# A change to a kernel

A Trainium2 kernel in raw Bass. Each change is traced through the code before it is run; then its result is given, and at the end why.

## The inputs

From the reference program:

~~~python
D_MODEL = 2048
BATCH = 1
SEQ = 256
DEPTH = 1
RET_HEADS = 4
RET_HEAD_DIM = 256
RET_WIDTH = RET_HEADS * RET_HEAD_DIM
RET_CHUNK = 128
RET_ROPE_THETA = 10000.0
MOBA_HEADS = 8
MOBA_HEAD_DIM = 128
MOBA_WIDTH = MOBA_HEADS * MOBA_HEAD_DIM
MOBA_BLOCK = 256
MOBA_TOPK = 3
MOBA_Q_CHUNK = 64
ROPE_THETA = 500000.0
ROT_DIM = MOBA_HEAD_DIM // 4
D_FF = 5632
CONV_WIDTH = 3
EPS = 1e-6
IN_SIZES = (RET_WIDTH, RET_WIDTH, RET_WIDTH, RET_WIDTH,
            MOBA_WIDTH, MOBA_WIDTH, MOBA_WIDTH,
            D_MODEL, D_MODEL)
IN_TOTAL = sum(IN_SIZES)
BRANCH_WIDTH = 1024
N_BRANCH = 3
A_HEADS = 8
A_KV_HEADS = 2
A_HEAD_DIM = 128
A_WIDTH = A_HEADS * A_HEAD_DIM
IDX_HEADS = 16
IDX_DIM = 64
TOPK_MAX = 256
IDX_SCALE = (IDX_DIM ** -0.5) * (IDX_HEADS ** -0.5)
A_SCALE = A_HEAD_DIM ** -0.5
B_HEADS = 8
B_Q_RANK = 512
B_KV_RANK = 256
B_NOPE = 128
B_ROPE = 64
B_QK_DIM = B_NOPE + B_ROPE
B_V = 128
B_WIDTH = B_HEADS * B_V
B_SCALE = B_QK_DIM ** -0.5
ROPE_THETA_2 = 10000.0
def setup_inputs(seed=0):
    out = dict(first_inputs(seed))
    for name, value in second_inputs(seed + 1).items():
        if name != "x":
            out[name + "_2"] = value
    return out
def setup_inputs(seed=0):
    import zlib
    import numpy as np
    out = dict(_drawn_inputs(seed))
    spreads = {}
    factors = {'ret_norm_w': 3.061,
     'conv_b': 6.304,
     'norm_g_2': 5.932,
     'mem_norm_g_2': 8.0,
     'a_q_norm_g_2': 8.0,
     'a_k_norm_g_2': 8.0,
     'b_q_lat_norm_g_2': 8.0,
     'b_kv_lat_norm_g_2': 8.0,
     'b_q_norm_g_2': 8.0,
     'b_k_norm_g_2': 8.0,
     'c_q_norm_g_2': 8.0,
     'c_k_norm_g_2': 8.0}
    for name, (base, spread) in spreads.items():
        noise = np.random.default_rng([zlib.crc32(name.encode()), seed]).standard_normal(out[name].shape)
        drawn = base * np.exp(spread * noise) if base else spread * noise
        out[name] = __import__('jax').numpy.asarray(drawn.astype(out[name].dtype))
    for name, factor in factors.items():
        out[name] = (out[name] * factor).astype(out[name].dtype)
    return out
~~~

## The kernel

This version passes the check below. Parts that the changes do not touch are left out, as marked.

~~~python
from contextlib import ExitStack
import concourse.bass as bass
import numpy as np
from concourse import mybir
F32 = mybir.dt.float32
F32R = mybir.dt.float32r
I32 = mybir.dt.int32
ALU = mybir.AluOpType
ACT = mybir.ActivationFunctionType
AX_X = mybir.AxisListType.X
ds = bass.ds
P = 128
D = 2048
S = 256
T = S // P
FF = 5632
CH = 512
GK = 2
# ... lines 19 to 24 left out
W = 1024
NCH = D // CH
GD = KT // GK
GW = W // P // GK
# ... lines 29 to 49 left out
MOBA0, RET0, C0, A0, B0, HEADS = 0, 8, 12, 16, 24, 28
PAR = {}
# ... lines 52 to 62 left out
def make_constants():
# ... lines 64 to 72 left out
    for h in range(4):
        lg = np.log1p(-np.exp2(-5.0 - h))
        own = np.where(tri, np.exp(lg * np.maximum(i[:, None] - i[None, :], 0)), 0)
        across = np.exp(lg * (i[:, None] + 1.0)) * np.exp(lg * (P - 1.0 - i[None, :]))
        decay[:, h] = np.concatenate([own.T, across.T, own.T], 1) / 16.0
# ... lines 78 to 101 left out
class At:
    def __init__(self, base, i=0, per=0):
        self.base, self.i, self.per = base, i, per
    def count(self, k=0):
        return self.base + k + self.i * self.per if self.per else self.base + k
    def slot(self, k):
        return (self.base + k) % RING
    def turn(self, k):
        n = (self.base + k) // RING
        return n + self.i * (self.per // RING) if self.per else n
class Chain:
    def __init__(self, wait, sem):
        self.wait, self.sem, self.total, self.k, self.i, self.per = wait, sem, 0, 0, 0, 0
    def link(self, ins):
        self.k += 1
        ins.then_inc(self.sem, 1)
# ... lines 118 to 123 stand in the diff
def build(nc, x_in, mem_in, w_stream, params, final_w, pos_pack, constants, out):
    with ExitStack() as ctx:
        def sem(name):
            return ctx.enter_context(nc.semaphore(name))
        START = DMA_SCRATCH + P
# ... lines 129 to 133 left out
        def sb(name, shape, dt, at):
            return nc.alloc_sbuf_tensor_at(name, shape, dt, offset=at)
        KB = 1024
        at_x, at_ht, at_pa, at_pb, at_u2 = take(16 * KB), take(32 * KB), take(36 * KB), take(16 * KB), take(16 * KB)
        at_u0, at_u1 = take(16 * KB), take(16 * KB)
        X = sb("X", [P, T, D], F32, at_x)
        HT = sb("HT", [P, KT, 2, S], F32R, at_ht)
# ... lines 141 to 144 left out
        MEMR = sb("MEMR", [P, T, D], F32, at_pa + 16 * KB)
# ... lines 146 to 148 left out
        MERGED = {"merged1": sb("MERGED1", [P, T, D], F32, at_pb), "merged2": sb("MERGED2", [P, T, D], F32, at_pa + 20 * KB)}
        at_sgx = take(16 * KB)
# ... lines 151 to 153 left out
        U = [sb("U0", [P, 8, 2, S], F32R, at_u0), sb("U1", [P, 8, 2, S], F32R, at_u1),
             sb("U2", [P, 8, 2, S], F32R, at_u2)]
        ACTT = sb("ACTT", [P, FT, 2, S], F32R, at_u0)
        FINALW = sb("FINALW", [P, D], F32, at_u0 + 8 * KB)
        FU = sb("FU", [P, FT, S + 2], F32, at_u1)
        FC = sb("FC", [P, FT, S], F32, at_u1 + 4160)
        FY = sb("FY", [P, 2, S], F32, at_u1 + 4160 + 4 * KB)
        FA = sb("FA", [P, FT, S], F32, at_pa + 16 * KB)
        FP = sb("FP", [P, FT, S], F32, at_pa + 20 * KB)
        DECAY = sb("DECAY", [P, 4, CAUS], F32, at_u2 + 8 * KB)
# ... lines 164 to 167 left out
        LATT = sb("LATT", [P, 6, 2, S], F32R, at_sgx + 4 * KB)
        SG = {"merge_moba": sb("SG_MOBA", [P, T, CH], F32, at_u2), "merge_c": sb("SG_C", [P, T, CH], F32, at_u2 + 12 * KB),
              "merge_a": sb("SG_A", [P, T, CH], F32, at_pa + 12 * KB)}
        TMP = sb("TMP", [P, T, CH], F32, at_pa + 16 * KB)
        SQQ = sb("SQQ", [P, T, 1536], F32, at_x)
        SQK = sb("SQK", [P, T, 8, P], F32, at_pa + 12 * KB)
        QK = sb("QK", [P, 2, T, 256], F32, at_x)
        QKT = sb("QKT", [P, 2, 2, S], F32, at_x + 4 * KB)
        SC = sb("SC", [P, 512], F32, at_x + 8 * KB)
        PR = sb("PR", [P, 512], F32, at_x + 10 * KB)
        PT = sb("PT", [P, 512], F32, at_x + 12 * KB)
        OF = sb("OF", [P, T, 256], F32, at_x + 14 * KB)
        VH = sb("VH", [P, 2, T, P], F32, at_u2 + 14 * KB)
# ... lines 181 to 188 stand in the diff
        BPR = sb("BPR", [P, 2, CAUS], F32, at_sgx + 8 * KB)
        BPT = sb("BPT", [P, 2, CAUS], F32, at_sgx + 11 * KB)
        BOF = sb("BOF", [P, 2, T, P], F32, at_sgx + 14 * KB)
        DI = sb("DI", [P, 8, P], I32, at_x)
        OH = sb("OH", [P, 2, 8, P], F32R, at_x + 4 * KB)
        BE = sb("BE", [64, 8, P], F32, at_x + 12 * KB)
        RAW = sb("RAW", [P, RING, GK, CH], F32, take(16 * KB))
        WH = sb("WH", [P, RING, GK, CH], F32R, take(16 * KB))
        WL = sb("WL", [P, RING, GK, CH], F32R, take(16 * KB))
# ... lines 198 to 205 left out
        MSC = sb("MSC", [P, T, NCH], F32, take(32))
        MST = sb("MST", [P, 2, T, 8], F32, take(128))
# ... lines 208 to 212 left out
        assert cursor[0] <= nc.sbuf_usable_end
# ... lines 214 to 219 left out
        def par(name, k=0, n=1):
            o = k + PAR[name][0]
            return PARAM[:, ds(o, n)]
        def gate_chunk(col):
            return SGX[:, ds(col * T, T * CH)].rearrange("p (t n) -> p t n", t=T)
        ident = con("ident")
# ... lines 226 to 266 left out
        qk_fixed = sem("qk_fixed")
        qk_tr = sem("qk_tr")
        qkt_ready = sem("qkt_ready")
# ... lines 270 to 282 left out
        head_out = sem("head_out")
# ... lines 284 to 323 left out
        block = ctx.enter_context(nc.Block())
        MOBA = dict(d=[128], causal=True, dv=128, scale=128 ** -0.5, u=1)
        RET = dict(d=[128, 128], causal=True, dv=256, scale=None, u=0)
# ... lines 327 to 361 left out
        def _(pool):
# ... lines 363 to 365 left out
            ch = Chain(hold, pool_chain)
# ... lines 367 to 404 left out
            with pool.Fori(0, 4) as h:
# ... lines 406 to 408 left out
                for a in range(2):
# ... lines 410 to 418 left out
                    if a:
                        ins.then_inc(qk_fixed, 1)
# ... lines 421 to 440 left out
            with pool.Fori(0, 4) as h:
# ... lines 442 to 447 left out
                pool.tensor_tensor(f, f, MS[:, 0:4].unsqueeze(2).broadcast_to([P, 4, 256]), ALU.mult).then_inc(qk_fixed, 1)
            ch.leave(4)
            hold(prod_free, 2 + PROD0["b_proj"])
            hold(head_out, C0 + 4 + 1)
            link(pool.tensor_copy(QK[:, 1, :, 0:64], PAC[:, 7, :, IK]))
            pool.tensor_copy(QK[:, 1, :, 64:P], PAC[:, 7, :, IK]).then_inc(idx_fixed, 1)
            with pool.Fori(0, 2) as i:
# ... lines 455 to 469 left out
            with pool.Fori(0, 2) as kv:
                for r in range(4):
                    hold(qk_tr, At(A0 + r, kv, 4).count(1))
# ... lines 473 to 476 left out
                    pool.tensor_tensor(QK[:, 0, :, 0:P], q, MST[:, 0, :, ds(kv * 4 + r, 1)].broadcast_to([P, T, P]),
                                       ALU.mult).then_inc(qk_fixed, 1)
# ... lines 479 to 484 left out
            with pool.Fori(0, 4) as i:
                ch.enter(i, 1 + 1 + 5)
                hold(qk_tr, At(B0, i, 1).count(1))
# ... lines 488 to 490 left out
                pool.tensor_tensor(BN[:, 0].rearrange("p r t d -> p t r d"), q[:, :, :, 0:P],
                                   q_rms.broadcast_to([P, T, 2, P]), ALU.mult)
                pool.tensor_tensor(BR[:, 0], q[:, :, :, P:192], q_rms.broadcast_to([P, T, 2, 64]), ALU.mult)
                pool.tensor_tensor(BN[:, 1].rearrange("p r t d -> p t r d"), k[:, :, :, 0:P],
# ... lines 495 to 504 stand in the diff
            ch.leave(4)
        @block.tensor
        def _(pe):
            def group(g, j, body):
# ... lines 509 to 523 left out
            def product(g, n, j, nq, left, steps=None, before=None, cols=CH):
                pe.wait_ge(prod_free, n.count(1))
                for q in range(nq):
# ... lines 527 to 529 left out
                    if steps:
                        steps(j + q)
            def products(name, parts, i, steps=None, before=None):
                per = sum(nq for nq, _ in parts)
                j = 0
                for m, (nq, left) in enumerate(parts):
                    g, n = At(GROUP0[name], i, per), At(PROD0[name] + m, i, len(parts))
                    product(g, n, j, nq, left, (lambda p: steps(i, p)) if steps else None, before)
                    j += nq
            def product_loop(name, iters, parts, steps=None, first=0):
                with pe.Fori(first, iters) as i:
                    products(name, parts, i, steps)
            def straight(name, count, nq, left, steps=None, before=None):
                for m in range(count):
                    product(At(GROUP0[name]), At(PROD0[name] + m), m * nq, nq, left, steps, before)
            def transposes(name, src, ks):
                for k in ks:
# ... lines 547 to 549 left out
                    for t in range(T):
                        ins = pe.transpose(PS[:, 4 + at % 4, t * P:(t + 1) * P], src[:, t, k * P:(k + 1) * P], ident)
# ... lines 552 to 560 left out
            def head_transpose(br, H, parts):
                pe.wait_ge(qk_fixed, H.count(1))
                pe.wait_ge(head_out, H.count(1))
# ... lines 564 to 568 left out
                ins.then_inc(qk_tr, 1)
            def head_scores(br, H):
                pe.wait_ge(qkt_ready, H.count(1))
# ... lines 572 to 596 left out
            def moba_output(H, M, r):
                pe.wait_ge(v_copied, M.count(1))
                pe.wait_ge(head_out, H.count(1))
# ... lines 600 to 622 left out
            pe.sem_inc(qk_tr, 1)
# ... lines 624 to 658 left out
            def moba_step(i, p):
                for r in range(2):
                    H = At(MOBA0 + r, i, 2)
                    if p - 8 * r == 3:
                        pe.wait_ge(qk_tr, H.count(2))
                        pe.sem_inc(qkt_ready, 1)
# ... lines 665 to 687 left out
            pe.wait_ge(head_out, RET0 + 4 + 1)
            def up_steps(name, chunks_before):
                def steps(p):
                    if merged_tiles(p):
                        if name == "merged1":
                            pe.wait_ge(bias_copied, NBIAS + 1)
                        pe.wait_ge(merged_ready, chunks_before + p // GW)
                        transposes(name, MERGED[name], merged_tiles(p))
                return steps
            def out_steps(name, chunks_before):
                def steps(p):
# ... lines 699 to 706 left out
            steps, before = out_steps("merged1", 0)
# ... lines 708 to 790 left out
            def index_step(_, p):
                if p % 2 and p // 2 < PAIRS:
                    pe.wait_ge(idx_fixed, p // 2 + 2)
                    if p == 1:
                        for t in range(T):
                            pe.transpose(PS[:, 5, t * P:(t + 1) * P], QK[:, 1, t, 0:P], ident)
                    for t in range(T):
                        ins = pe.transpose(PS[:, 4, t * P:(t + 1) * P], QK[:, 0, t, 0:P], ident)
                    ins.then_inc(idx_tr, 1)
                elif p % 2 == 0 and 0 < p // 2 <= PAIRS:
# ... lines 801 to 808 left out
            products("b_proj", [(GD, HT)] * 3, 0, index_step)
# ... lines 810 to 819 left out
            products("gates_b0", [(GD, HT)], 0, latent_tiles)
            pe.wait_ge(tr_lo, TR["lat"] + 6)
            product_loop("merge_c", 2, [(GD, HT), (GW, U[0])] * 2, a_step)
# ... lines 823 to 827 left out
            def pair_transpose(H):
                pe.wait_ge(qk_fixed, H.count(1))
                pe.wait_ge(head_out, H.count(1))
                for a in range(2):
                    for r in range(2):
                        for t in range(T):
                            pe.transpose(PS[:, 4 + a, r * S + t * P:r * S + (t + 1) * P], BN[:, a, r, t, :], ident)
# ... lines 835 to 844 stand in the diff
                        pe.matmul(PS[:, 6 + r, cols[t]], BQT[:, r, t * P:(t + 1) * P], BQT[:, 2 + r, 0:(t + 1) * P],
                                  start=t == 0, stop=False, skip_group_check=True)
                for t in range(T):
                    for r in range(2):
                        d = slice(64 * r, 64 * r + 64)
                        ins = pe.matmul(PS[:, 6 + r, cols[t]], BQT[d, 4, t * P:(t + 1) * P], BQT[d, 5, 0:(t + 1) * P],
                                        start=False, stop=t == T - 1, skip_group_check=True)
                ins.then_inc(scores, 1)
            def pair_probs(H):
                pe.wait_ge(probs, H.count(1))
                for r in range(2):
                    for b in range(3):
                        ins = pe.transpose(PS[:, 4 + r, b * P:(b + 1) * P], BPR[:, r, b * P:(b + 1) * P], ident)
# ... lines 858 to 867 left out
            def pair_output(H):
                pe.wait_ge(o_rows, H.count(1))
                for r in range(2):
                    for t in range(T):
                        ins = pe.transpose(PS[:, 7, r * S + t * P:r * S + (t + 1) * P], BOF[:, r, t, :], ident)
# ... lines 873 to 890 stand in the diff
            steps, before = out_steps("merged2", NCH)
            straight("out2", NCH - 1, GD, HT, steps, before)
            g, n = At(GROUP0["out2"]), At(PROD0["out2"] + NCH - 1)
            pe.wait_ge(prod_free, n.count(1))
# ... lines 895 to 909 left out
        @block.scalar
        def _(act):
            ch = Chain(act.wait_ge, act_chain)
            link = ch.link
            def split(g, j):
                act.wait_ge(raw_landed[g.slot(j)], g.turn(j) * 16 + 16)
                if g.per or g.base + j >= RING:
                    act.wait_ge(group_used, g.count(j + 1 - RING))
                act.activation(WH[:, g.slot(j)], RAW[:, g.slot(j)], ACT.Copy).then_inc(hi_split, 1)
            def evacuate(n, end, dst):
                act.wait_ge(group_used, end)
                pair = 2 * (n.base % 2)
                act.activation(dst, PS[:, pair:pair + 2, :], ACT.Copy).then_inc(prod_free, 1)
            def evacuations(name, g, i, p, per_iter, dst, func=ACT.Copy, x_scale=False):
                if p % GD == GD - 1:
# ... lines 925 to 928 left out
                    o = dst(i * (per_iter * CH) + c * CH if n.per else c * CH)
# ... lines 930 to 933 left out
            def scaled_by_x(o, pair, func):
                for t in range(T):
                    ins = act.activation(o[:, t], PS[:, pair + t, :], func, scale=XR[:, t:t + 1])
# ... lines 937 to 954 left out
            def transposed(name, dst, ks, gain):
                for k in ks:
                    at = TR[name] + k
                    act.wait_ge(tr_done, at + 1)
                    act.activation(dst[:, k, 0, :], PS[:, 4 + at % 4, 0:S], ACT.Copy,
                                   scale=par(gain, k) if gain else 1.0).then_inc(tr_hi, 1)
            def head_transpose(br, H, gains, parts=2):
                act.wait_ge(qk_tr, H.count(2))
                for a in range(parts):
                    whole = len(set(br["d"])) == 1 and not gains
                    for c, n in enumerate([P] if whole else br["d"]):
                        w = S * len(br["d"]) if whole else S
                        dst = QKT[:, a].rearrange("p c s -> p (c s)")[0:n, c * S:c * S + w]
                        ins = act.activation(dst, PS[0:n, 4 + a, c * S:c * S + w], ACT.Copy,
                                             scale=par(gains[a], c) if gains and c < PAR[gains[a]][1] else 1.0)
                ins.then_inc(qkt_ready, 1)
# ... lines 971 to 976 left out
            def head_probs(br, H):
                act.wait_ge(pt_done, H.count(1))
                n = CAUS if br["causal"] else 512
                act.activation(PT[:, 0:n], PS[:, 7, 0:n], ACT.Copy).then_inc(pt_ready, 1)
            def head_output(br, H, h):
# ... lines 982 to 984 left out
                for c in range(nd):
                    dst = U[br["u"]][:, ds(h * nd + c, 1), 0, :]
                    ins = act.activation(dst, PS[:, bank:bank + 1, c * S:(c + 1) * S], ACT.Copy,
                                         scale=par("ret", h * nd + c) if br is RET else 1.0)
# ... lines 989 to 1008 left out
            act.activation(WH[:, 0, 0], RAW[:, 0, 0], ACT.Copy).then_inc(half_split, 1)
            act.activation(WH[:, 0, 1], RAW[:, 0, 1], ACT.Copy).then_inc(hi_split, 1)
# ... lines 1011 to 1017 left out
            for p in range(GD - 1, 2 * GD):
# ... lines 1019 to 1025 left out
                if p in (GD, GD + 1):
# ... lines 1027 to 1030 left out
                    ins = act.activation(JUNK[:, t, :], X[:, t, :], ACT.Square, scale=D ** -0.5, accum_out=XR[:, t:t + 1])
                    if t:
                        ins.then_inc(norm_ms, 1)
                if p in (GD + 3, 2 * GD - 1):
# ... lines 1035 to 1037 left out
                    scaled_by_x(MQKV[:, :, c * CH:(c + 1) * CH], 2 * c, ACT.Copy).then_inc(prod_free, 1)
            act.wait_ge(par_loaded, 16)
            act.activation(REL[:, 0, :], par("rel", 0, 32), ACT.Copy).then_inc(rel_hi, 1)
            act.wait_ge(ang_ready, 1)
            act.wait_ge(tables_loaded, 16)
            for a in range(2):
                act.activation(ROPE[:, 1, a], ANG[:, 0], ACT.Sin)
                ins = act.activation(ROPE[:, 0, a], ANG[:, 1], ACT.Sin, scale=-1.0, bias=con("hpi"))
            ins.then_inc(rope_ready, 1)
            project("moba_proj", 3, lambda c: MQKV[:, :, ds(c, CH)], first=1)
            def moba_step(i, p):
                for r in range(2):
                    st = head_steps(MOBA, At(MOBA0 + r, i, 2), At(r, i, 2), i * 2 + r, None, (None, 3, 6, 7))
                    if p - 8 * r in st:
                        st[p - 8 * r]()
# ... lines 1053 to 1062 stand in the diff
                        if steps:
                            steps(i, p)
                        b, r = p // (GD + GW), p % (GD + GW)
                        if r == GD - 1:
                            n = At(PROD0[name] + 2 * b, i, 2 * chunks)
                            act.wait_ge(group_used, g.count(p + 1))
                            act.wait_ge(prod_free, n.count(2))
                            pair = 2 * (n.base % 2)
                            if name == "merge_moba":
# ... lines 1072 to 1078 stand in the diff
                    head_transpose(RET, H, None)
                elif p == 7:
                    act.wait_ge(pv_done, H.count(1))
                    mean_squares([(PS[:, 4, t * 256:(t + 1) * 256], MS[:, t:t + 1]) for t in range(T)], 1 / 16.0, o_ms, JK[:])
                elif p == 10:
                    head_output(RET, H, i)
            act.wait_ge(head_out, RET0 + 1)
            act.dma_start(POSB[:], pos_pack[:, 0:POSN]).then_inc(pos_loaded, 16)
            merge("merge_moba", NCH, 1, 1, ret_step)
            def bias_step(i, p):
# ... lines 1089 to 1094 left out
                act.activation(BE[:].rearrange("p (b q) s -> p b (q s)", b=2), PS[0:64, 4:6, :], ACT.Copy).then_inc(bias_copied, 1)
                act.wait_ge(bias_copied, k.count(2))
                act.dma_start(bias_scratch[:, s % 3, ds(i * 16 + s // 3 * 8, 8), :], BE[:]).then_inc(bias_stored, 16)
            act.wait_ge(head_out, RET0 + 4 + 1)
            act.dma_start(MEMR[:], rows(mem_in)).then_inc(mem_loaded, 16)
            project("gates_ret", 2, gate_chunk, bias_step, func=ACT.Sigmoid)
            for p in range(NCH * GW):
# ... lines 1102 to 1104 left out
                if p % GW == 1:
                    cols = slice(p // GW * CH, (p // GW + 1) * CH)
                    act.dma_start(X[:, :, cols], rows(x_in)[:, :, cols]).then_inc(x_loaded, 16)
                transposed("merged1", HT, merged_tiles(p), None)
                if p == 3:
                    act.wait_ge(mem_loaded, 16)
                    for t in range(T):
                        ins = act.activation(JUNK[:, t, :], MEMR[:, t, :], ACT.Square, scale=D ** -0.5, accum_out=MS[:, t:t + 1])
                    ins.then_inc(norm_ms, 1)
            def chunk_squares(c):
# ... lines 1115 to 1117 left out
                for t in range(T):
                    ins = act.activation(JUNK[:, t, c * CH:(c + 1) * CH], X[:, t, c * CH:(c + 1) * CH], ACT.Square,
                                         scale=D ** -0.5, accum_out=MSC[:, t, c:c + 1])
                return ins
            for p in range(NCH * GD):
# ... lines 1123 to 1127 left out
                if 20 <= p < 28:
                    act.wait_ge(mem_turned, 16)
                    for k in (2 * p - 40, 2 * p - 39):
                        act.activation(MEMT[:, k, 0, :], MEMX[:, k], ACT.Copy,
                                       scale=par("mem", k)).then_inc(mem_hi, 1)
# ... lines 1133 to 1142 left out
            def up_copy(u, end, f, tile):
# ... lines 1144 to 1146 left out
                act.activation(FC[:, f, :], PS[:, 4 * (u.base % 2) + f, 0:S], ACT.Copy).then_inc(ffn_copied, 1)
# ... lines 1148 to 1150 left out
            def block_hi(blk, end):
# ... lines 1152 to 1154 left out
                act.activation(ACTT[:, :, 0, :], FP[:], ACT.Copy).then_inc(ffn_hi, 1)
# ... lines 1156 to 1186 left out
            for p in range(2 * GD):
# ... lines 1188 to 1192 left out
                if p in (4, 5):
                    act.wait_ge(x_done, p - 2)
                    ins = act.activation(PS[:, 4:8, :].rearrange("p b n -> p (b n)"), X[:, p - 4, :], ACT.Square,
                                         scale=D ** -0.5, accum_out=MST[:, 0, 0, p - 4:p - 3])
# ... lines 1197 to 1234 left out
            act.wait_ge(head_out, C0 + 4 + 1)
            squares = [(PAC[:, h // 4, t, h % 4 * P:(h % 4 + 1) * P], MST[:, 0, t, h:h + 1]) for h in range(8) for t in range(T)]
            squares += [(PAC[:, 2, t, h * P:(h + 1) * P], MST[:, 1, t, h:h + 1]) for h in range(2) for t in range(T)]
            def index_step(p):
                if p % 2 and p // 2 < PAIRS:
# ... lines 1240 to 1242 left out
                    act.activation(QKT[:, 0, 0, :], PS[:, 4, 0:S], ACT.Copy).then_inc(idx_ready, 1)
# ... lines 1244 to 1271 left out
            def gates_b(name, chunk, count, steps=None):
                for p in range(count * GD):
                    split(At(GROUP0[name]), p + RING)
                    evacuations(name, At(GROUP0[name]), 0, p, count, lambda c: gate_chunk(chunk * CH + c), ACT.Sigmoid)
                    if steps:
                        steps(p)
            def latent_steps(p):
                if p == 2:
                    act.activation(PB[:, :, PB_Z:PB_Z + W], PB[:, :, PB_Z:PB_Z + W], ACT.Silu).then_inc(gate_ready, 1)
                elif 3 <= p < 6:
# ... lines 1282 to 1288 left out
            merge("merge_c", 2, 2, 0, a_step)
            g0, n0 = GROUP0["b_up"], PROD0["b_up"]
            scale = 192 ** -0.5
            def square_q(c):
                act.wait_ge(prod_free, 2 + n0 + c + 1)
                cols = slice(c * CH, (c + 1) * CH)
                return act.activation(SQQ[:, :, cols], QB[:, :, cols], ACT.Square, scale=scale)
            def square_k(c):
                act.wait_ge(prod_free, 2 + n0 + 3 + c + 1)
                src = KVB[:, :, c * CH:(c + 1) * CH].rearrange("p t (h d) -> p t h d", h=2)[:, :, :, 0:P]
                return act.activation(SQK[:, :, 2 * c:2 * c + 2, :], src, ACT.Square, scale=scale)
            for p in range(10):
                split(At(g0), p + RING)
                if p == 0:
                    act.wait_ge(head_out, A0 + 8 + 1)
# ... lines 1304 to 1310 left out
                if p == 6:
                    square_q(2).then_inc(bq_sq, 1)
                if p > 6:
                    square_k(p - 7)
            square_k(3).then_inc(bk_sq, 1)
# ... lines 1316 to 1341 stand in the diff
            for p in range(NCH * GW):
                split(At(GROUP0["up_b"]), p + RING)
                transposed("merged2", HT, merged_tiles(p), None)
            for p in range(NCH * GD):
                if p + RING < NCH * GD:
                    split(At(GROUP0["out2"]), p + RING)
                if p in (1, 2):
                    transposed("merged2", HT, merged_tiles(NCH * GW + p), None)
# ... lines 1350 to 1358 left out
        @block.vector
        def _(dve):
            ch = Chain(dve.wait_ge, dve_chain)
            link = ch.link
# ... lines 1363 to 1366 left out
            def stream(name, iters, per, steps=None, first=0):
                with dve.Fori(first, iters) as i:
                    for p in range(per):
                        split(At(GROUP0[name], i, per), p + RING)
                        if steps:
                            steps(i, p)
# ... lines 1373 to 1403 left out
                    link(dve.scalar_tensor_tensor(out=SC[:, 0:CAUS], in0=PS[:, 6, 0:CAUS], scalar=br["scale"], in1=mask,
                                                  op0=ALU.mult, op1=ALU.add))
                    cut, end = P, CAUS
                else:
                    link(dve.tensor_scalar(SC[:], PS[:, 6, :], br["scale"], None, ALU.mult))
# ... lines 1409 to 1411 left out
            def head_values(br, H, gate):
                dv = br["dv"]
                if br is RET:
                    dve.wait_ge(o_rstd, At(H.base - RET0, H.i, H.per).count(1))
# ... lines 1416 to 1429 left out
            def moba_turn(H, a0):
                dve.wait_ge(qk_fixed, H.count(1))
# ... lines 1432 to 1436 left out
                if a0:
                    ins.then_inc(qk_tr, 1)
# ... lines 1439 to 1444 left out
            def head_output(br, H, h):
# ... lines 1446 to 1457 left out
                ins.then_inc(head_out, 1)
# ... lines 1459 to 1462 left out
            dve.memset(U[1][:, 0, :, :].bitcast(F32), 0.0).then_inc(warm_ready, 1)
# ... lines 1464 to 1469 left out
            for b in range(4):
                own = slice(32 * b, 32 * b + 32)
                dve.tensor_tensor(ident[own, own], col[own], row[own], ALU.is_equal).then_inc(ident_made, 1)
# ... lines 1473 to 1486 left out
            dve.tensor_tensor(REL[:, 1, :], par("rel", 0, 32), REL[:, 0, :].bitcast(F32), ALU.subtract).then_inc(rel_lo, 1)
# ... lines 1488 to 1503 left out
            stream("moba_proj", 3, 2 * GD, first=1)
            def moba_block(i, more):
                for p in range(2 * GD):
# ... lines 1507 to 1511 left out
                    elif s == 4:
                        moba_scale(H)
                    elif s == 7:
# ... lines 1515 to 1519 left out
            with dve.Fori(0, 3) as i:
                ch.enter(i, 4)
                moba_block(i, True)
            ch.leave(3)
# ... lines 1524 to 1534 stand in the diff
                        if steps:
                            steps(i, p)
                        b, r = p // (GD + GW), p % (GD + GW)
                        if r == GD + GW - 1:
                            n = At(PROD0[name] + 2 * b + 1, i, 2 * chunks)
                            dve.wait_ge(prod_free, n.count(2))
                            dve.wait_ge(group_used, g.count(p + 1))
                            ps = PS[:, 2 * (n.base % 2):2 * (n.base % 2) + 2, :]
                            m = merged[:, :, ds(i * (chunks * CH) + b * CH, CH)]
                            dve.tensor_tensor(TMP[:] if add else m, ps, SG[name][:], ALU.mult).then_inc(prod_free, 1)
# ... lines 1545 to 1550 stand in the diff
                if p in st:
                    st[p]()
            merge("merge_moba", NCH, 1, MERGED["merged1"], 0, ret_step)
            def bias_step(i, p):
                if p + 2 not in BIAS_AT:
# ... lines 1556 to 1565 left out
            with dve.Fori(0, 2) as i:
                ch.enter(i, len(BIAS_AT))
# ... lines 1568 to 1570 left out
            ch.leave(2)
            def up_chunk(name, merged, c):
                n, end = PROD0[name] + c, GROUP0[name] + (c + 1) * GW
# ... lines 1574 to 1579 left out
                dve.tensor_tensor(merged[:, :, cols], merged[:, :, cols], gated, ALU.add).then_inc(merged_ready, 1)
            dve.wait_ge(prod_free, 2 + PROD0["up_ret"])
            for p in range(NCH * GW):
                split(At(GROUP0["up_ret"]), p + RING)
                transposed("merged1", HT, merged_tiles(p), None)
                if p % GW == GW - 1:
                    up_chunk("up_ret", MERGED["merged1"], p // GW)
# ... lines 1587 to 1787 left out
            merge("merge_c", 2, 2, MERGED["merged2"], 4 * 2, a_step)
# ... lines 1789 to 1792 left out
                    dve.tensor_reduce(MST[:, 0].rearrange("p t h -> p (t h)"), SQQ[:].rearrange("p t (h d) -> p (t h) d", d=192),
                                      AX_X, ALU.add).then_inc(bq_ms, 1)
            dve.wait_ge(bk_sq, 1)
            dve.tensor_reduce(MST[:, 1].rearrange("p t h -> p (t h)"), SQK[:].rearrange("p t h d -> p (t h) d"),
                              AX_X, ALU.add).then_inc(bk_ms, 1)
# ... lines 1798 to 1812 stand in the diff
                    for r in range(2):
                        for t in range(T):
                            ins = dve.scalar_tensor_tensor(out=BOF[:, r, t], in0=PS[:, 6, r * S + t * P:r * S + (t + 1) * P],
# ... lines 1816 to 1827 stand in the diff
            for p in range(NCH * GW):
                split(At(GROUP0["up_b"]), p + RING)
                transposed("merged2", HT, merged_tiles(p), None)
                if p % GW == GW - 1:
                    up_chunk("up_b", MERGED["merged2"], p // GW)
            dve.wait_ge(x_back, 16)
            for p in range(NCH * GD):
                if p + RING < NCH * GD:
                    split(At(GROUP0["out2"]), p + RING)
                if p in (1, 2):
                    transposed("merged2", HT, merged_tiles(NCH * GW + p), None)
# ... lines 1839 to 1844 left out
                elif p % GD == GD - 1:
# ... lines 1846 to 1851 left out
def lay_out(x):
# ... lines 1853 to 1897 left out
    def par(name, value):
        o, n = PAR[name]
        pack[:, o:o + n] = value
# ... lines 1901 to 1944 left out
~~~

## The check

Each version is built for the chip and then run in the instruction-level simulator with its race detector on. The run must end, and the outputs must be finite and agree with the reference within bounds. A version can fail by a data race, a semaphore race, a deadlock, NaN or inf, wrong values, a read of memory that it has not written, or a refusal by the build. The simulator fills memory that was never written with NaN and refuses most reads of bytes that still belong to an earlier tile.

## Change 1, to the kernel above

~~~diff
--- before.py
+++ after.py
@@ -118,6 +118,9 @@
         self.wait(self.sem, self.total + self.k + self.i * self.per if self.per else self.total + self.k)
     def enter(self, i, per):
         self.total, self.k, self.i, self.per = self.total + self.k, 0, i, per
+    def again(self, i):
+        assert self.k == self.per, (self.k, self.per)
+        self.k, self.i = 0, i
     def leave(self, n):
         assert self.k == self.per, (self.k, self.per)
         self.total, self.k, self.i, self.per = self.total + n * self.per, 0, 0, 0
@@ -181,8 +184,9 @@
         POSB = sb("POSB", [P, POSN], I32, at_u2 + 4 * KB)
         ANG = sb("ANG", [P, 2, T, 32], F32, at_u1)
         ANGI = sb("ANGI", [P, T * 32], I32, at_u1 + KB)
-        BN = sb("BN", [P, 2, 2, T, P], F32, at_x)
-        BR = sb("BR", [P, 2, T, 2, 64], F32, at_x + 4 * KB)
+        BQK = sb("BQK", [P, 12, P], F32, at_x)
+        BN = BQK[:, 0:8].rearrange("p (a r t) d -> p a r t d", a=2, r=2)
+        BR = BQK[:, 8:12].rearrange("p (a t) (r d) -> p a t r d", a=2, r=2)
         BQT = sb("BQT", [P, 6, S], F32, at_x + 6 * KB)
         BSC = sb("BSC", [P, 2, CAUS], F32, at_x + 12 * KB)
         BTMP = sb("BTMP", [P, 256], F32, at_x + 15 * KB)
@@ -495,10 +499,10 @@
                                    k_rms.broadcast_to([P, T, 2, P]), ALU.mult)
                 link(pool.tensor_tensor(BR[:, 1], PB[:, :, PB_KPE].unsqueeze(2).broadcast_to([P, T, 2, 64]),
                                         k_rms.broadcast_to([P, T, 2, 64]), ALU.mult))
-                f = BR[:].rearrange("p a t r d -> p a (t r) d")
+                f = BQK[:, 8:12].rearrange("p (a t) (r d) -> p a (t r) d", a=2, r=2)
                 gains = par("brope", 0, 128).rearrange("p (a d) -> p a d", a=2).unsqueeze(2).broadcast_to([P, 2, T * 2, 64])
                 link(pool.tensor_tensor(f, f, gains, ALU.mult))
-                x = BR[:].rearrange("p a t r d -> p (a t) r d")
+                x = BQK[:, 8:12].rearrange("p n (r d) -> p n r d", r=2)
                 cos, sin = [ROPE[:, n].rearrange("p a t d -> p (a t) d").unsqueeze(2).broadcast_to([P, 2 * T, 2, 32]) for n in range(2)]
                 t1, t2 = [tile[:, 0:256].rearrange("p (n r d) -> p n r d", n=2 * T, r=2) for tile in (JK, BTMP)]
                 rotate(x[:, :, :, 0:32], x[:, :, :, 32:64], cos, sin, t1, t2, qk_fixed)
@@ -835,10 +839,11 @@
                 for a in range(2):
                     for t in range(T):
                         ins = pe.transpose(PS[:, 6, a * S + t * P:a * S + (t + 1) * P],
-                                           BR[:, a, t].rearrange("p r d -> p (r d)"), ident)
+                                           BQK[:, 8 + a * T + t], ident)
                 ins.then_inc(qk_tr, 1)
             def pair_scores(H):
                 pe.wait_ge(qkt_ready, H.count(1))
+                pe.wait_ge(head_out, H.count(1))
                 cols = (slice(0, P), slice(P, CAUS))
                 for r in range(2):
                     for t in range(T):
@@ -873,18 +878,19 @@
                 ins.then_inc(ot_done, 1)
             def b_step(i, p):
                 H = At(B0, i, 1)
-                if p == 1:
+                if p == 1 and isinstance(i, int):
                     pair_transpose(H)
-                elif p == 3:
+                elif p == 4:
                     pair_scores(H)
-                elif p == 6:
+                elif p == 7:
                     pair_probs(H)
-                elif p == 7:
+                elif p == 8:
                     pair_values(H, i)
-                elif p == 9:
+                elif p == 10:
                     pair_output(H)
             products("gates_b1", [(GD, HT)], 0)
-            product_loop("merge_a", NCH, [(GD, HT), (GW, U[1])], b_step)
+            products("merge_a", [(GD, HT), (GW, U[1])], 0, b_step)
+            product_loop("merge_a", NCH, [(GD, HT), (GW, U[1])], b_step, first=1)
             products("gates_b", [(GD, HT)] * 2, 0)
             pe.wait_ge(head_out, HEADS + 1)
             straight("up_b", NCH, GW, U[2], up_steps("merged2", NCH))
@@ -1053,10 +1059,9 @@
             project("ret_proj", 4, lambda c: PA[:, :, ds(c, CH)], moba_step)
             act.wait_ge(prod_free, 2 + PROD0["merge_moba"])
             act.activation(PA[:, :, 3 * W:4 * W], PA[:, :, 3 * W:4 * W], ACT.Silu).then_inc(gate_ready, 1)
-            def merge(name, iters, chunks, links=0, steps=None):
+            def merge(name, iters, chunks, links=0, steps=None, apart=0):
                 per = chunks * (GD + GW)
-                with act.Fori(0, iters) as i:
-                    ch.enter(i, links)
+                def block(i):
                     g = At(GROUP0[name], i, per)
                     for p in range(per):
                         split(g, p + RING)
@@ -1072,7 +1077,12 @@
                                 scaled_by_x(SG[name][:], pair, ACT.Sigmoid).then_inc(prod_free, 1)
                             else:
                                 act.activation(SG[name][:], PS[:, pair:pair + 2, :], ACT.Sigmoid).then_inc(prod_free, 1)
-                ch.leave(iters)
+                if apart:
+                    block(0)
+                with act.Fori(apart, iters) as i:
+                    ch.enter(i, links)
+                    block(i)
+                ch.leave(iters - apart)
             def ret_step(i, p):
                 H = At(RET0, i, 1)
                 if p == 4:
@@ -1316,26 +1326,30 @@
             gates_b("gates_b1", 1, 1)
             def b_step(i, p):
                 H = At(B0, i, 1)
-                if p == 1:
+                if p == 2 and not isinstance(i, int):
+                    act.wait_ge(qk_tr, H.count(2))
+                    act.activation(BQT[:, 0:2, :], BQT[:, 0:2, :], ACT.Copy, scale=par("bqn"))
+                    act.activation(BQT[:, 2:4, :], BQT[:, 2:4, :], ACT.Copy, scale=par("bkn")).then_inc(qkt_ready, 1)
+                elif p == 2:
                     act.wait_ge(qk_tr, H.count(2))
                     act.activation(BQT[:, 0:2, :], PS[:, 4, :].rearrange("p (r s) -> p r s", r=2), ACT.Copy, scale=par("bqn"))
                     act.activation(BQT[:, 2:4, :], PS[:, 5, :].rearrange("p (r s) -> p r s", r=2), ACT.Copy, scale=par("bkn"))
                     act.activation(BQT[:, 4:6, :], PS[:, 6, :].rearrange("p (a s) -> p a s", a=2), ACT.Copy).then_inc(qkt_ready, 1)
-                elif p == 4:
+                elif p == 5:
                     act.wait_ge(maxima, At(20, i, 1).count(1))
                     for t, cols in enumerate((slice(0, P), slice(P, CAUS))):
                         for r in range(2):
                             ins = act.activation(BPR[:, r, cols], BSC[:, r, cols], ACT.Exp, bias=BNM[:, t, r:r + 1],
                                                  accum_out=BRS[:, t, r:r + 1])
                     ins.then_inc(probs, 1)
-                elif p == 6:
+                elif p == 7:
                     act.wait_ge(pt_done, H.count(1))
                     act.activation(BPT[:], PS[:, 4:6, 0:CAUS], ACT.Copy).then_inc(pt_ready, 1)
-                elif p == 9:
+                elif p == 10:
                     act.wait_ge(ot_done, H.count(1))
                     act.activation(U[2][:, ds(i * 2, 2), 0, :], PS[:, 7, :].rearrange("p (r s) -> p r s", r=2),
                                    ACT.Copy).then_inc(ot_hi, 1)
-            merge("merge_a", NCH, 1, 0, b_step)
+            merge("merge_a", NCH, 1, 0, b_step, apart=1)
             act.wait_ge(head_out, HEADS + 1)
             act.dma_start(X[:], rows(x_scratch)).then_inc(x_back, 16)
             gates_b("gates_b", 2, 2)
@@ -1524,11 +1538,10 @@
             moba_block(3, False)
             dve.wait_ge(gate_ready, 1)
             dve.wait_ge(decay_loaded, 16)
-            def merge(name, iters, chunks, merged, links=0, steps=None):
+            def merge(name, iters, chunks, merged, links=0, steps=None, apart=False):
                 add = name == "merge_a"
                 per = chunks * (GD + GW)
-                with dve.Fori(0, iters) as i:
-                    ch.enter(i, links)
+                def block(i):
                     g = At(GROUP0[name], i, per)
                     for p in range(per):
                         split(g, p + RING)
@@ -1545,6 +1558,18 @@
                             if add:
                                 dve.wait_ge(prod_free, n.count(3))
                                 dve.tensor_tensor(m, m, TMP[:], ALU.add)
+                if apart:
+                    ch.enter(0, links)
+                    block(0)
+                    with dve.Fori(1, iters - 1) as i:
+                        ch.again(i)
+                        block(i)
+                    ch.again(iters - 1)
+                    block(iters - 1)
+                else:
+                    with dve.Fori(0, iters) as i:
+                        ch.enter(i, links)
+                        block(i)
                 ch.leave(iters)
             def ret_step(i, p):
                 st = head_steps(RET, At(RET0, i, 1), None, i, lambda t: PA[:, t, ds(i * 256 + 3 * W, 256)], (5, 8, 10))
@@ -1798,15 +1823,30 @@
             for p in range(GD):
                 split(At(GROUP0["gates_b1"]), p + RING)
             dve.wait_ge(gate_ready, 4)
+            def pair_turn(H, h):
+                if h == 0:
+                    dve.wait_ge(qk_fixed, H.count(1))
+                a = h // 2
+                for b in range(h % 2 * 2, h % 2 * 2 + 2):
+                    ins = dve.transpose(BQT[32 * b:32 * b + 32].rearrange("p n (t s) -> p (n t) s", t=T)[:, :, 32 * a:32 * a + 32],
+                                        BQK[32 * a:32 * a + 32, :, 32 * b:32 * b + 32])
+                if h == 7:
+                    ins.then_inc(qk_tr, 1)
             def b_step(i, p):
                 H = At(B0, i, 1)
-                if p == 3:
+                own, ahead = not (isinstance(i, int) and i == 0), not (isinstance(i, int) and i == NCH - 1)
+                if own and p < 2:
+                    pair_turn(H, 6 + p)
+                if ahead and 7 <= p < 11:
+                    for h in ((0, 1), (2,), (3, 4), (5,))[p - 7]:
+                        pair_turn(At(B0 + 1, i, 1), h)
+                if p == 4:
                     dve.wait_ge(scores, H.count(1))
                     link(dve.scalar_tensor_tensor(out=BSC[:], in0=PS[:, 6:8, 0:CAUS], scalar=192 ** -0.5,
                                                   in1=con("mask").unsqueeze(1).broadcast_to([P, 2, CAUS]), op0=ALU.mult, op1=ALU.add))
                     dve.tensor_reduce(BNM[:, 0], BSC[:, :, 0:P], AX_X, ALU.max, negate=True)
                     dve.tensor_reduce(BNM[:, 1], BSC[:, :, P:CAUS], AX_X, ALU.max, negate=True).then_inc(maxima, 1)
-                elif p == 7:
+                elif p == 8:
                     dve.wait_ge(probs, H.count(1))
                     link(dve.reciprocal(BRI[:], BRS[:]))
                     dve.wait_ge(pv_done, H.count(1))
@@ -1816,12 +1856,12 @@
                                                            scalar=BRI[:, t, r:r + 1], in1=PB[:, t, ds((i * 2 + r) * P + PB_Z, P)],
                                                            op0=ALU.mult, op1=ALU.mult)
                     ins.then_inc(o_rows, 1)
-                elif p == 9:
+                elif p == 10:
                     dve.wait_ge(ot_hi, H.count(1))
                     u = U[2][:, ds(i * 2, 2)]
                     dve.tensor_tensor(u[:, :, 1, :], PS[:, 7, :].rearrange("p (r s) -> p r s", r=2), u[:, :, 0, :].bitcast(F32),
                                       ALU.subtract).then_inc(head_out, 1)
-            merge("merge_a", NCH, 1, MERGED["merged2"], 2, b_step)
+            merge("merge_a", NCH, 1, MERGED["merged2"], 2, b_step, apart=True)
             for p in range(2 * GD):
                 split(At(GROUP0["gates_b"]), p + RING)
             dve.wait_ge(prod_free, 2 + PROD0["up_b"])
~~~

### Trace

1. Hunks in order.
- `Chain.again(i)`: resets `k` and `i`, keeps `total` and `per`.
- `BQK` [P,12,P] at `at_x` replaces `BN` and `BR`, which become views of it.
- Pool: `f` and `x` are re-expressed on `BQK[:, 8:12]`.
- PE: the bank 6 transposes read `BQK[:, 8 + a*T + t]`; `pair_scores` gains a wait on `head_out`.
- PE `b_step`: transposes only in trip 0; steps move to p = 4, 7, 8, 10; trip 0 is peeled.
- ACT `merge`: `apart` peels trip 0.
- ACT `b_step`: trips 1 to 3 scale `BQT[:, 0:4]` in place at p = 2; steps at p = 5, 7, 10.
- DVE `merge`: trips 0 and 3 are peeled.
- DVE `pair_turn`: 32×32 transposes from `BQK` to `BQT`; waits on `qk_fixed`, increments `qk_tr`.

2. Layout. `BQK` takes 12·128·4 = 6144 bytes and ends where `BQT` starts (`at_x + 6 KB`). Rows 0:8 are the old `BN` at 0 to 4 KB, rows 8:12 the old `BR` at 4 to 6 KB. Row n is a·4 + r·2 + t for `BN` and 8 + a·2 + t for `BR`. In `BQT` rearranged as `(n t)`, index 2n + t holds q for n = 0, 1, k for n = 2, 3 and rope for n = 4, 5. The two numberings match.

3. Transpose blocks. Output partitions 32b.., columns 32a..; input partitions 32a.., columns 32b... That is out[32b+i, m, 32a+j] = in[32a+j, m, 32b+i]. h = 0..7 gives a = h//2 and b in {0,1} or {2,3}: all 16 blocks. For pair i+1, h = 0..5 run in trip i and h = 6, 7 at p = 0, 1 of trip i+1. The Trainium skill, "VectorE: DVE Perf Modes", states that the VectorE transpose works on 32×32 blocks into SBUF, which these are. Each has one SBUF input, so the two-input quadrant hang does not apply. The view `f` merges `(t r)` with t stride 128 and r stride 64 × 2, which is contiguous.

4. `qk_tr` counts, B0 = 24. Pool trip i waits for 25 + i. The PE increment in trip 0 gives 26, ACT waits 26. DVE h = 7 in trips 1, 2, 3 gives 27, 28, 29; ACT waits `H.count(2)` = 27, 28, 29. Could pool overwrite `BQK` while it is read? Pool trip 1 waits 26, after the PE transposes; trip 2 waits 27, attached to the last DVE transpose of pair 1. Closed by `hold(qk_tr, At(B0, i, 1).count(1))`.

5. `qk_fixed`. Pair 1's h = 0 waits `At(25, 0, 1).count(1)` = 26, the value pool trip 1 produces; pair 3 waits 28. Pool trip 1 needs only `qk_tr` 26, so no cycle forms. The next increment needs `qk_tr` from the same DVE stream, so each value has one source.

6. Does `pair_turn` overwrite `BQT` while PE still reads it? The PE reads are the `pair_scores` matmuls, ending in `then_inc(scores, 1)`. DVE waits `dve.wait_ge(scores, H.count(1))` at p = 4, and the first ahead write is at p = 7 of the same trip. ACT's writes of trip i precede `qkt_ready`, which precedes `scores`. Ordered. The in-place ACT scaling follows `qk_tr`, attached to h = 7; earlier transposes write disjoint blocks on the same FIFO queue.

7. Chains. DVE `links` = 2: `enter(0, 2)`, two links per block, `again` asserts k = 2. Waits are total + k + 2i; `leave(4)` adds 8. ACT has `links` = 0, and `merge_c` left k = per = 0. `apart` = 0 reproduces the old loop. GW = 4 follows from W, P, GK; GD depends on KT, which is left out; with KT = 16, per = 12 and p = 10 exists.

8. PSUM waits removed with `pair_transpose`. It carried `pe.wait_ge(head_out, H.count(1))`; the wait now stands in `pair_scores`, before banks 6 and 7 are written. In trip 1 it waits for 26, DVE's p = 10 subtraction of trip 0 that reads bank 7. That follows ACT's `ot_hi` read of bank 7, and `ot_hi` follows `ot_done`, `o_rows` (bank 6 reads) and, through `pv_done`, ACT's reads of banks 4:6. `pair_probs` writes banks 4, 5 afterwards. In trip 0, ACT's bank 6 read precedes `qkt_ready`. All banks stay ordered. The lines of `pair_values` are left out.

9. Deadlock through the weight stream. PE `product` runs `steps(j + q)` after group q; ACT and DVE run `split(g, p + RING)`, which on ACT waits `group_used` ≥ p + 1, then their steps. Every stage moved by one, so relative positions are checked:
- ACT p = 2 waits DVE p = 1; DVE p = 0, 1 need only splits.
- PE p = 4 waits `qkt_ready` (ACT p = 2) and the previous `head_out`.
- DVE p = 4 waits `scores`; ACT p = 5 waits `maxima`.
- PE p = 7 waits `probs`; ACT p = 7 waits `pt_done`, then the gate evacuation at r = GD − 1 = 7, which waits `group_used` and `prod_free`.
- PE p = 8: the second product waits `prod_free` n.count(1), which needs evacuations of the previous trip, as before; then `pair_values` needs ACT p = 7.
- DVE p = 7 runs two turns, p = 8 runs h = 2, then waits `probs`, `pv_done`. PE group 8 needs splits made at p = 8 − RING, already issued.
- PE p = 10 waits `o_rows` (DVE p = 8); ACT p = 10 waits `ot_done`; DVE p = 10 waits `ot_hi`.
No wait points at a later step.

10. Pool trip i+1 against other users. It writes `JK`, `BTMP` and `BQK`; `BSC` sits at 12 to 15 KB and `BTMP` at 15 KB, disjoint. It starts at the same semaphore value as before, so its overlap with pair i is of the kind `qk_tr` already bounded. The first `BQK` reads (PE trip 0) follow pool's writes under that name via `qk_fixed` 25; all 12 rows are written. `BQT` is fully written by ACT in trip 0.

11. Peeled trips. With integer i, `ds(i * 2, 2)` and `At.count` give plain numbers; `isinstance` is false for the loop variables here, so DVE trips 1, 2 have `own` and `ahead`, trip 0 only `ahead`, trip 3 only `own`. `u[:, :, 1, :]` uses the same slicing. Values: gains `bqn`, `bkn` are per-partition over d, which is the partition of `BQT`; rows 4:6 need no scale.

12. Weighing. No fault is found in the printed lines. The riskiest new access is the DVE write of `BQT` for the next pair at p = 7, closed by `dve.wait_ge(scores, H.count(1))` at p = 4; next is the bank 7 write, closed by the new `head_out` wait. The remaining risk is the builder's handling of a 12-block fp32 transpose across quadrants, on which the Trainium skill does not say. The forecast is a pass.

Verdict before the run: it passes the check (chance of passing: 72 in 100).

### Result

The version passed the check. It also gave the right result on a Trainium2 chip.

## Why change 1 passed

A near version read memory that it had not written, or went out of bounds:

~~~text
RuntimeError: Attempt to read data for sbuf tensor BQK_100 (id: 57) accessed memory that's potentially conflicting with
  - BN_96 (line 138, 
~~~

From that version to this one:

~~~diff
--- before.py
+++ after.py
@@ -185,9 +185,9 @@
         ANG = sb("ANG", [P, 2, T, 32], F32, at_u1)
         ANGI = sb("ANGI", [P, T * 32], I32, at_u1 + KB)
-        BN = sb("BN", [P, 2, 2, T, P], F32, at_x)
-        BR = sb("BR", [P, 2, T, 2, 64], F32, at_x + 4 * KB)
+        BQK = sb("BQK", [P, 12, P], F32, at_x)
+        BN = BQK[:, 0:8].rearrange("p (a r t) d -> p a r t d", a=2, r=2)
+        BR = BQK[:, 8:12].rearrange("p (a t) (r d) -> p a t r d", a=2, r=2)
         BQT = sb("BQT", [P, 6, S], F32, at_x + 6 * KB)
         BSC = sb("BSC", [P, 2, CAUS], F32, at_x + 12 * KB)
-        BQK = sb("BQK", [P, 12, P], F32, at_x)
         BTMP = sb("BTMP", [P, 256], F32, at_x + 15 * KB)
         BPR = sb("BPR", [P, 2, CAUS], F32, at_sgx + 8 * KB)
@@ -500,8 +500,8 @@
                 link(pool.tensor_tensor(BR[:, 1], PB[:, :, PB_KPE].unsqueeze(2).broadcast_to([P, T, 2, 64]),
                                         k_rms.broadcast_to([P, T, 2, 64]), ALU.mult))
-                f = BR[:].rearrange("p a t r d -> p a (t r) d")
+                f = BQK[:, 8:12].rearrange("p (a t) (r d) -> p a (t r) d", a=2, r=2)
                 gains = par("brope", 0, 128).rearrange("p (a d) -> p a d", a=2).unsqueeze(2).broadcast_to([P, 2, T * 2, 64])
                 link(pool.tensor_tensor(f, f, gains, ALU.mult))
-                x = BR[:].rearrange("p a t r d -> p (a t) r d")
+                x = BQK[:, 8:12].rearrange("p n (r d) -> p n r d", r=2)
                 cos, sin = [ROPE[:, n].rearrange("p a t d -> p (a t) d").unsqueeze(2).broadcast_to([P, 2 * T, 2, 32]) for n in range(2)]
                 t1, t2 = [tile[:, 0:256].rearrange("p (n r d) -> p n r d", n=2 * T, r=2) for tile in (JK, BTMP)]
@@ -840,5 +840,5 @@
                     for t in range(T):
                         ins = pe.transpose(PS[:, 6, a * S + t * P:a * S + (t + 1) * P],
-                                           BR[:, a, t].rearrange("p r d -> p (r d)"), ident)
+                                           BQK[:, 8 + a * T + t], ident)
                 ins.then_inc(qk_tr, 1)
             def pair_scores(H):
~~~

The most fragile place is the new reader of the first 6 KB at `at_x`. `pair_turn` transposes `BQK[32 * a:32 * a + 32, :, 32 * b:32 * b + 32]`, all 12 rows in one operand, so those bytes must have been written under the name `BQK`. The rule is the check's own, and the message states it: most reads are refused where the bytes still belong to another tensor, and this one was.

In the near version `BN` and `BR` were separate allocations at `at_x` and `at_x + 4 * KB`, and `BQK` was a third name over the same 6144 bytes. Pool wrote `BN` and `BR`; no printed line wrote `BQK`. The message names tensor `BQK_100` against `BN_96`; the reading instruction is likely the first transpose of `pair_turn`, h = 0 at p = 7 of trip 0.

The line `BN = BQK[:, 0:8].rearrange(...)` and its `BR` counterpart close this: pool's four products now write rows 0:8 and 8:12 of `BQK` itself. Timing was alike in both versions, through `dve.wait_ge(qk_fixed, H.count(1))`. The addresses also coincide, so the near version would likely have read the right bytes on a chip (not run). `BQT` is protected by `dve.wait_ge(scores, H.count(1))` at p = 4.

The trace in hindsight. Steps 1 and 10 decided it: `BN` and `BR` as views, and `BQK` written "under that name" before its first read. Step 12 ranked the `BQT` overwrite as the riskiest access and left this one unnamed. Two clauses are false, neither affecting the result: step 9 says every stage moved by one, but `pair_transpose` stays at p = 1; step 10 calls the PE transposes of trip 0 the first `BQK` reads, but pool's in-place product on `f` reads rows 8:12 earlier, after pool has written them. Steps 4 and 5 took the starting values of `qk_tr` and `qk_fixed` from the waits, with earlier increments left out; step 7 assumed KT = 16; step 8 used `pv_done` from the unprinted `pair_values`; step 10 closed pool's overlap on likeness to the earlier code. The doubt over the 12-block fp32 transpose across quadrants is settled: it built, and the chip result was right.

To carry over. When a new instruction reads several hand-placed SBUF tensors as one operand under a new name, check that the writers write through that same tensor; most reads through a second allocation at the same offset, of bytes written under the first name, are refused by the simulator, while views of one allocation are accepted.
